# A change to a kernel

A Trainium2 kernel in Tile for eight cores. Each change is traced through the code before it is run; then its result is given, and at the end why.

## The inputs

From the reference program:

~~~python
D_MODEL = 1024
BATCH = 1
SEQ = 1024
DEPTH = 1
CONV_CH = D_MODEL // 2
CONV_K = 3
N_HEADS = 8
HEAD_DIM = (D_MODEL // 2) // N_HEADS
N_KV_HEADS = 2
GQA = N_HEADS // N_KV_HEADS
N_BRANCH = 3
CMP_BLOCK = 32
CMP_STRIDE = 16
CMP_HIDDEN = 256
SEL_BLOCK = 64
SEL_TOP = 16
WINDOW = 512
Q_BLOCK = 128
D_FF = ((8 * D_MODEL // 3 + 255) // 256) * 256
NORM_EPS = 1e-6
kernel_name = "hymba_conv_nsa_alibi_block"
_drawn_inputs = setup_float32
def setup_float32(seed: int = 0) -> dict:
    key = jax.random.key(0)
    ks = jax.random.split(key, 20)
    nrm = jax.random.normal
    d_in = sum(_proj_sizes())
    f = jnp.float32
    return {
        "x": nrm(ks[0], (BATCH, SEQ, D_MODEL), f),
        "norm1_g": 1.0 + 0.1 * nrm(ks[1], (DEPTH, D_MODEL), f),
        "w_in": nrm(ks[2], (DEPTH, D_MODEL, d_in), f) * D_MODEL ** -0.5,
        "conv_w": nrm(ks[3], (DEPTH, CONV_K, CONV_CH), f) * CONV_K ** -0.5,
        "k_cmp_pos": 0.1 * nrm(ks[4], (DEPTH, CMP_BLOCK, HEAD_DIM), f),
        "k_cmp_w1": nrm(ks[5], (DEPTH, CMP_BLOCK * HEAD_DIM, CMP_HIDDEN), f) * (CMP_BLOCK * HEAD_DIM) ** -0.5,
        "k_cmp_w2": nrm(ks[6], (DEPTH, CMP_HIDDEN, HEAD_DIM), f) * CMP_HIDDEN ** -0.5,
        "v_cmp_pos": 0.1 * nrm(ks[7], (DEPTH, CMP_BLOCK, HEAD_DIM), f),
        "v_cmp_w1": nrm(ks[8], (DEPTH, CMP_BLOCK * HEAD_DIM, CMP_HIDDEN), f) * (CMP_BLOCK * HEAD_DIM) ** -0.5,
        "v_cmp_w2": nrm(ks[9], (DEPTH, CMP_HIDDEN, HEAD_DIM), f) * CMP_HIDDEN ** -0.5,
        "gn_conv_g": 1.0 + 0.1 * nrm(ks[10], (DEPTH, CONV_CH), f),
        "gn_nsa_g": 1.0 + 0.1 * nrm(ks[11], (DEPTH, N_HEADS * HEAD_DIM), f),
        "w_out": nrm(ks[12], (DEPTH, CONV_CH + N_HEADS * HEAD_DIM, D_MODEL), f) * (CONV_CH + N_HEADS * HEAD_DIM) ** -0.5,
        "norm2_g": 1.0 + 0.1 * nrm(ks[13], (DEPTH, D_MODEL), f),
        "w_gate": nrm(ks[14], (DEPTH, D_MODEL, D_FF), f) * D_MODEL ** -0.5,
        "w_up": nrm(ks[15], (DEPTH, D_MODEL, D_FF), f) * D_MODEL ** -0.5,
        "w_down": nrm(ks[16], (DEPTH, D_FF, D_MODEL), f) * D_FF ** -0.5,
        "norm_f_g": 1.0 + 0.1 * nrm(ks[17], (D_MODEL,), f),
    }
def setup_float32(seed=0):
    import zlib
    import numpy as np
    out = dict(_drawn_inputs(seed))
    spreads = {}
    factors = {'k_cmp_pos': 8.0}
    for name, (base, spread) in spreads.items():
        noise = np.random.default_rng([zlib.crc32(name.encode()), seed]).standard_normal(out[name].shape)
        drawn = base * np.exp(spread * noise) if base else spread * noise
        out[name] = __import__('jax').numpy.asarray(drawn.astype(out[name].dtype))
    for name, factor in factors.items():
        out[name] = (out[name] * factor).astype(out[name].dtype)
    return out
def setup_inputs():
    return {k: jnp.asarray(v).astype(jnp.bfloat16) for k, v in setup_float32(0).items()}
~~~

## The kernel

This version passes the check below. Parts that the changes do not touch are left out, as marked.

~~~python
import numpy as np
import ml_dtypes
import concourse.bass as bass
from concourse import mybir
from concourse.libnrt import PhysicalAddress
from concourse.masks import make_identity
from concourse.replica_groups import get_dma_mask_from_physical, logical_to_physical_core_id
AF = mybir.ActivationFunctionType
ALU = mybir.AluOpType
AX = mybir.AxisListType
BF = mybir.dt.bfloat16
F32 = mybir.dt.float32
GROUPS = [list(range(8))]
NEG = -1e30
GC = 0.7978845608028654
EPS = 1e-6
def input_shard_spec():
    return {
        "k_cmp_w1": (None, None, ("core_a", "core_b", "hbm")),
        "v_cmp_w1": (None, None, ("core_a", "core_b", "hbm")),
        "w_gate": (None, None, "hbm"),
        "w_up": (None, None, "hbm"),
        "w_down": (None, "hbm", None),
    }
def _to(arm, r):
    base = arm.logical - arm.logical % 8
    phys = logical_to_physical_core_id(base + r, arm.node_id_4)
    mask = get_dma_mask_from_physical(arm.pa.phys, phys)
    return dict(pid=PhysicalAddress.from_phys(phys).pnc, routing_id=arm.pa.rid, dma_engine_mask=mask)
def _landed(arm, senders):
    base = arm.logical - arm.logical % 8
    to = logical_to_physical_core_id(base + arm.logical % 8, arm.node_id_4)
    return sum(bin(get_dma_mask_from_physical(logical_to_physical_core_id(base + r, arm.node_id_4), to)).count("1")
               for r in senders)
def _tables():
    j = np.arange(1024)
    kc = np.stack([np.ones(1024), 32.0 * (j // 32), j % 32, np.ones(1024), np.ones(1024)])
# ... lines 38 to 49 left out
    masks = np.concatenate([mu, mu.T, mw, mw.T, mcq], axis=1)
    hm = np.ones((8, 2))
    hm[0] = 0.0
    c = lambda v: np.ascontiguousarray(v).astype(ml_dtypes.bfloat16)
    return c(kc), c(qc), c(kcc), c(masks), c(mc.T), np.ascontiguousarray(hm).astype(np.float32)
def kernel(tc, ins, outs):
# ... lines 56 to 58 left out
    t_kc = nc.inline_tensor(kc_np, name="t_kc")
    t_qc = nc.inline_tensor(qc_np, name="t_qc")
    t_kcc = nc.inline_tensor(kcc_np, name="t_kcc")
    t_masks = nc.inline_tensor(masks_np, name="t_masks")
    t_mct = nc.inline_tensor(mct_np, name="t_mct")
    t_hm = nc.inline_tensor(hm_np, name="t_hm")
    w_in = ins["w_in"][0].rearrange("(k p) c -> p k c", p=128)
    w_out = ins["w_out"][0].rearrange("(k p) c -> p k c", p=128)
    w_gate = ins["w_gate"][0].rearrange("(k p) c -> p k c", p=128)
    w_up = ins["w_up"][0].rearrange("(k p) c -> p k c", p=128)
    w_down = ins["w_down"][0].rearrange("(k p) c -> p k c", p=128)
    with tc.sbuf_pool(name="sb", bufs=1) as sb, tc.sbuf_pool(name="wk", bufs=2) as wk, \
            tc.psum_pool(name="pp", bufs=2) as pp:
        def ps_a(name, dt=F32, shape=None):
            return pp.tile(shape or [128, 512], dt, name=name, tag="pa", bufs=3)
        def ps_b(name, dt=F32, shape=None):
            return pp.tile(shape or [128, 512], dt, name=name, tag="pb", bufs=2)
        def ps_o(name, dt=F32, shape=None):
            return pp.tile(shape or [128, 512], dt, name=name, tag="po", bufs=1)
        def sml(name, dt=F32, shape=None):
            return pp.tile(shape or [128, 512], dt, name=name, tag="sml", bufs=1)
        def mid(name, dt=F32, shape=None):
            return pp.tile(shape or [128, 512], dt, name=name, tag="mid", bufs=1)
        def wslot(name, tag, shape=None):
            return sb.tile(shape or [128, 8, 512], BF, name=name, tag=tag)
        pid = nc.sync.partition_id()
        def hold(dma, on):
            tc.add_manual_dep(dma.ins, on.ins.name, mybir.DependencyInfo(mybir.DependencyClass.Sync, mybir.DependencyReason.DATA), reason="exchange first")
        x_sb = sb.tile([128, 1024], BF, name="x_sb", tag="t8")
        nc.sync.dma_start(out=x_sb[:], in_=ins["x"][0, bass.ds(pid * 128, 128), :])
        xh = sb.tile([2, 1024], BF, name="xh", tag="t2")
        hoff = nc.sync.snap((pid * 128 + 1022) % 1024)
        nc.sync.dma_start(out=xh[:], in_=ins["x"][0, bass.ds(hoff, 2), :])
        vecs = sb.tile([68, 128], BF, name="vecs")
        nc.scalar.dma_start(out=vecs[0:8, :], in_=ins["norm1_g"].rearrange("o (r f) -> (o r) f", f=128))
        nc.scalar.dma_start(out=vecs[8:16, :], in_=ins["norm2_g"].rearrange("o (r f) -> (o r) f", f=128))
        nc.scalar.dma_start(out=vecs[16:20, :], in_=ins["gn_conv_g"].rearrange("o (r f) -> (o r) f", f=128))
        nc.scalar.dma_start(out=vecs[20:24, :], in_=ins["gn_nsa_g"].rearrange("o (r f) -> (o r) f", f=128))
        nc.scalar.dma_start(out=vecs[24:36, :], in_=ins["conv_w"].rearrange("o k (r f) -> (o k r) f", f=128))
        nc.scalar.dma_start(out=vecs[36:52, :], in_=ins["k_cmp_pos"].rearrange("o (r a) d -> (o r) (a d)", a=2))
        nc.scalar.dma_start(out=vecs[52:68, :], in_=ins["v_cmp_pos"].rearrange("o (r a) d -> (o r) (a d)", a=2))
        hm = sb.tile([2, 1], F32, name="hm")
        nc.sync.dma_start(out=hm[:], in_=t_hm[bass.ds(pid, 1), :].rearrange("o t -> t o"))
        w1 = {}
        wkv = sb.tile([128, 8, 792], BF, name="wkv", tag="B")
        wq = wslot("wq", "A")
        for half in range(2):
            nc.sync.dma_start(out=wkv[:, half * 4:half * 4 + 4], in_=w_in[:, half * 4:half * 4 + 4, 2048:2840])
        for half in range(2):
            nc.sync.dma_start(out=wq[:, half * 4:half * 4 + 4], in_=w_in[:, half * 4:half * 4 + 4, 1536:2048])
        for kind in ("k", "v"):
            w1[kind] = sb.tile([128, 16, 32], BF, name="w1" + kind)
            nc.sync.dma_start(out=w1[kind][:], in_=ins[kind + "_cmp_w1"][0].rearrange("(j p) c -> p j c", p=128))
        qas = {b: sb.tile([69, 1024], BF, name="qa" + b) for b in "swc"}
        kas = {b: sb.tile([69, 1024], BF, name="ka" + b) for b in "sw"}
        kac = sb.tile([69, 63], BF, name="kac")
        for b in "swc":
            nc.sync.dma_start(out=qas[b][65:69, :], in_=t_qc[bass.ds(pid, 1)].rearrange("o r t -> (o r) t"))
            nc.gpsimd.memset(qas[b][64:65, :], 0.0)
        for b in "sw":
            nc.sync.dma_start(out=kas[b][64:69, :], in_=t_kc[:, :])
        nc.sync.dma_start(out=kac[64:69, :], in_=t_kcc[:, :])
        masks = sb.tile([128, 1016], BF, name="masks")
        nc.sync.dma_start(out=masks[:], in_=t_masks[:, :])
        mU, mUT, mW, mWT = (masks[:, i * 128:(i + 1) * 128] for i in range(4))
        mC = masks[:, 512:1016]
        mCT = sb.tile([63, 1024], BF, name="mCT")
        nc.sync.dma_start(out=mCT[:], in_=t_mct[:, :])
        w2 = {}
        for kind in ("k", "v"):
            w2[kind] = sb.tile([32, 8, 64], BF, name="w2" + kind)
            nc.sync.dma_start(out=w2[kind][:], in_=ins[kind + "_cmp_w2"][0].rearrange("(r p) c -> p r c", p=32))
        idt = sb.tile([128, 128], BF, name="idt")
        make_identity(nc, idt[:])
        pv = sml("pv", BF, [128, 68])
        nc.tensor.transpose(pv[:], vecs[:], idt[0:68, 0:68])
        vT = sb.tile([128, 68], F32, name="vT")
        nc.vector.tensor_copy(vT[:], pv[:])
        posT = sb.tile([128, 32], BF, name="posT")
        nc.vector.tensor_copy(posT[:], pv[:, 36:68])
        g1T, g2T, gcT, gnT, cwT = vT[:, 0:8], vT[:, 8:16], vT[:, 16:20], vT[:, 20:24], vT[:, 24:36]
        eps_m = sb.tile([128, 1], F32, name="eps_m")
        nc.vector.memset(eps_m[:], -0.5)
        def rstd(ss, n, width, name):
            ms = sb.tile([n, 1], F32, name=name + "_ms")
            nc.gpsimd.tensor_scalar(ms[:], ss, 1.0 / width, EPS, op0=ALU.mult, op1=ALU.add)
            r = sb.tile([n, 1], F32, name=name + "_r")
            nc.gpsimd.tensor_tensor(r[:], ms[:], eps_m[0:n], op=ALU.pow)
            return r
        junk = sb.tile([128, 1024], BF, name="junk")
        ss1 = sb.tile([128, 1], F32, name="ss1")
        nc.scalar.activation(junk[:], x_sb[:], AF.Square, accum_out=ss1[:])
        r1 = rstd(ss1[:], 128, 1024, "n1")
        ssh = sb.tile([2, 1], F32, name="ssh")
        nc.scalar.activation(junk[0:2], xh[:], AF.Square, accum_out=ssh[:])
        rh = rstd(ssh[:], 2, 1024, "nh")
        rhm = sb.tile([2, 1], F32, name="rhm")
        nc.gpsimd.tensor_tensor(rhm[:], rh[:], hm[:], op=ALU.mult)
        u = sb.tile([128, 1024], BF, name="u", tag="t3")
        nc.vector.tensor_scalar(u[:], x_sb[:], r1[:], None, op0=ALU.mult)
        uh = sb.tile([2, 1024], BF, name="uh", tag="t1")
        nc.vector.tensor_scalar(uh[:], xh[:], rhm[:], None, op0=ALU.mult)
        uT = sb.tile([128, 8, 130], BF, name="uT")
        ptr = ps_a("ptr", BF, [128, 8, 128])
        for k in range(8):
            nc.tensor.transpose(ptr[:, k], u[:, k * 128:(k + 1) * 128], idt[:])
        pth = sml("pth", BF, [128, 8, 2])
        for k in range(8):
            nc.tensor.transpose(pth[:, k], uh[:, k * 128:(k + 1) * 128], idt[0:2, 0:2])
        for hf in range(2):
            ks = slice(hf * 4, hf * 4 + 4)
            nc.vector.tensor_tensor(uT[:, ks, 2:130], ptr[:, ks], g1T[:, ks].unsqueeze(2).to_broadcast([128, 4, 128]), op=ALU.mult)
        nc.vector.tensor_tensor(uT[:, :, 0:2], pth[:], g1T.unsqueeze(2).to_broadcast([128, 8, 2]), op=ALU.mult)
        cb = sb.tile([32, 2], F32, name="cb")
        for ki, kind in enumerate(("k", "v")):
            pb = sml("pb", F32, [32, 1])
            for j in range(16):
                nc.tensor.matmul(pb[:], w1[kind][:, j], posT[:, ki * 16 + j:ki * 16 + j + 1], start=j == 0, stop=j == 15)
            nc.vector.tensor_copy(cb[:, ki:ki + 1], pb[:])
        xoff = [256, 512, 0, 128]
        cx = sb.tile([128, 4, 64], BF, name="cx")
        kx1 = sb.tile([64, 2, 2, 128], BF, name="kx1")
        qx = sb.tile([64, 8, 128], BF, name="qx", tag="t6")
        kx = sb.tile([64, 8, 2, 128], BF, name="kx", tag="t4")
        vx = sb.tile([128, 8, 134], BF, name="vx", tag="t7")
        nc.gpsimd.memset(vx[:], 1.0)
        rhs = lambda k: uT[:, k, 2:130]
        for a in range(4):
            pk = ps_a("pk", F32, [128, 128])
            for k in range(8):
                nc.tensor.matmul(pk[:], wkv[:, k, xoff[a]:xoff[a] + 128], rhs(k), start=k == 0, stop=k == 7)
            for h in range(2):
                hs = slice(h * 64, h * 64 + 64)
                if a < 2:
                    nc.scalar.copy(kx1[:, h, a], pk[hs])
                else:
                    ev = pk[hs].rearrange("p (t e) -> p e t", e=2)
                    nc.vector.tensor_copy(cx[0:64, (a - 2) * 2 + h], ev[:, 0])
                    nc.vector.tensor_copy(cx[64:128, (a - 2) * 2 + h], ev[:, 1])
        ck = sb.tile([128, 4, 8, 64], BF, name="ck", tag="t5")
        ckr = sb.tile([128, 8, 256], BF, name="ckr", tag="t9")
        with tc.collective(replica_groups=GROUPS, shared_outs=[ckr[:]], sems=1, stream="c") as cc:
            (s0,) = cc.sems
            cc.remote_dma_broadcast_einops(ckr[:], cx[:].rearrange("p a t -> p (a t)"), remote_sem=s0, repeat="R p f -> S p R f")
            cc.wait_inc(s0, 16, acquire=[ckr[:]])
        for a in range(4):
            nc.gpsimd.tensor_copy(ck[:, a], ckr[:, :, a * 64:a * 64 + 64])
        for h in range(2):
            nc.gpsimd.tensor_copy(kx[:, 4 * h:4 * h + 4], kx1[:, h].unsqueeze(1).to_broadcast([64, 4, 2, 128]))
        pvn = ps_b("pvn", F32, [128, 512])
        for k in range(8):
            nc.tensor.matmul(pvn[:, 0:128], rhs(k), wkv[:, k, 384:512], start=k == 0, stop=k == 7)
        for k in range(8):
            nc.tensor.matmul(pvn[:, 128:280], rhs(k), wkv[:, k, 640:792], start=k == 0, stop=k == 7)
        for h in range(2):
            for b in range(2):
                nc.vector.tensor_copy(vx[:, 4 * h:4 * h + 4, b * 65:b * 65 + 64],
                                      pvn[:, b * 128 + h * 64:b * 128 + h * 64 + 64].unsqueeze(1).to_broadcast([128, 4, 64]))
        sg = sb.tile([128, 24], F32, name="sg")
        nc.scalar.activation(sg[:], pvn[:, 256:280], AF.Tanh, scale=0.5)
        nc.vector.tensor_scalar(vx[:, :, 130:133], sg[:].rearrange("p (s b) -> p s b", b=3), 0.5, 0.5, op0=ALU.mult, op1=ALU.add)
        for hq in range(2):
            pq = ps_b("pq", F32, [64, 4, 128])
            for s in range(4):
                hd = hq * 4 + s
                for k in range(8):
                    nc.tensor.matmul(pq[:, s], wq[:, k, hd * 64:hd * 64 + 64], rhs(k), start=k == 0, stop=k == 7)
            nc.scalar.activation(qx[:, hq * 4:hq * 4 + 4], pq[:], AF.Copy, scale=0.125)
        vr = sb.tile([128, 8, 134], BF, name="vr")
        rt = lambda ap: ap.rearrange("p (r t) -> p r t", t=128)
        with tc.collective(replica_groups=GROUPS, shared_outs=[vr[:], qas["s"][:], kas["s"][:], kas["w"][:]], sems=4, stream="a") as cc:
            s0, s1, s2, s3 = cc.sems
            P2P = "R p S f -> S p R f"
            cc.remote_dma_broadcast_einops(rt(kas["s"][0:64, :]), kx[:, :, 0], remote_sem=s0, rearrange=P2P)
            cc.remote_dma_broadcast_einops(rt(kas["w"][0:64, :]), kx[:, :, 1], remote_sem=s1, rearrange=P2P)
            cc.remote_dma_broadcast_einops(vr[:], vx[:], remote_sem=s2, rearrange=P2P)
            cc.remote_dma_broadcast_einops(rt(qas["s"][0:64, :]), qx[:], remote_sem=s3, rearrange=P2P)
            cc.wait_inc(s0, 16, acquire=[kas["s"][:]])
            cc.wait_inc(s1, 16, acquire=[kas["w"][:]])
            cc.wait_inc(s2, 16, acquire=[vr[:]])
            cc.wait_inc(s3, 16, acquire=[qas["s"][:]])
        xq = nc.vector.tensor_copy(qas["w"][0:64, :], qas["s"][0:64, :])
        nc.gpsimd.tensor_copy(qas["c"][0:64, :], qas["s"][0:64, :])
        hsb = sb.tile([32, 2, 2, 63], BF, name="hsb")
        ckf = ck[:].rearrange("p a r t -> p a (r t)")
        for ki, kind in enumerate(("k", "v")):
            ph = sml("ph", F32, [32, 2, 63])
            for j in range(16):
                nc.tensor.matmul(ph[:], w1[kind][:, j], ckf[:, ki * 2:ki * 2 + 2, j:j + 497:8], start=j == 0, stop=j == 15)
            hv = wk.tile([32, 2, 63], F32, name="hv")
            nc.scalar.activation(hv[:], ph[:], AF.Identity, bias=cb[:, ki:ki + 1])
            h2 = wk.tile([32, 2, 63], F32, name="h2")
            nc.gpsimd.tensor_tensor(h2[:], hv[:], hv[:], op=ALU.mult)
            h3 = wk.tile([32, 2, 63], F32, name="h3")
            nc.gpsimd.tensor_scalar(h3[:], h2[:], 0.044715, 1.0, op0=ALU.mult, op1=ALU.add)
            h4 = wk.tile([32, 2, 63], F32, name="h4")
            nc.gpsimd.tensor_tensor(h4[:], h3[:], hv[:], op=ALU.mult)
            h5 = wk.tile([32, 2, 63], F32, name="h5")
            nc.scalar.activation(h5[:], h4[:], AF.Tanh, scale=GC)
            nc.vector.scalar_tensor_tensor(hsb[:, :, ki], h5[:], 1.0, hv[:], op0=ALU.add, op1=ALU.mult)
        hx = sb.tile([32, 8, 126], BF, name="hx")
        for h in range(2):
            nc.gpsimd.tensor_copy(hx[:, 4 * h:4 * h + 4], hsb[:, h].rearrange("p k n -> p (k n)").unsqueeze(1).to_broadcast([32, 4, 126]))
        hr = sb.tile([32, 8, 126], BF, name="hr")
# ... lines 263 to 266 left out
        vac = sb.tile([63, 65], BF, name="vac")
# ... lines 268 to 271 left out
        hrx = nc.vector.tensor_scalar(kac[0:64, :], pkc[:], 0.5, None, op0=ALU.mult)
# ... lines 273 to 276 left out
        o_x = sb.tile([128, 2, 8, 64], BF, name="o_x", tag="t6")
        o_acc = sb.tile([128, 8, 64], F32, name="o_acc", tag="t2")
        gcol = {"s": 131, "w": 132, "c": 130}
        vcol = {"s": 0, "w": 65}
        def add_group(i0, b, po, mode):
            isl = slice(i0, i0 + 4)
            rec = wk.tile([128, 4], F32, name="rec", bufs=4)
            if b == "c":
                den = wk.tile([128, 4], F32, name="den", bufs=2)
# ... lines 286 to 289 left out
            cf = wk.tile([128, 4], F32, name="cf", bufs=4)
# ... lines 291 to 294 left out
            else:
                tmp = wk.tile([128, 4, 64], F32, name="tmp", bufs=2)
# ... lines 297 to 299 left out
                else:
                    for e in range(2):
                        for t in range(2):
                            nc.vector.tensor_tensor(o_x[:, t, i0 + e:i0 + 4:2], tmp[:, t::2], o_acc[:, i0 + t:i0 + 4:2], op=ALU.add)
        def put_max(b, i, nm):
            pr = sml("pr", F32, [65, 128])
            nc.tensor.matmul(pr[64:65, :], nm, idt[:], start=True, stop=True)
            nc.scalar.copy(qas[b][64:65, i * 128:(i + 1) * 128], pr[64:65, :])
        def keys(b, i):
            return list(range(0 if b == "s" else max(0, i - 4), i + 1))
        maxes = {}
        probs = {}
        def stage_a(b, i):
# ... lines 313 to 316 left out
            nm = wk.tile([128, 1], BF, name="nm", bufs=6)
            part = wk.tile([128, 2], F32, name="part", bufs=4) if nch > 1 else None
# ... lines 319 to 337 left out
        def stage_b(b, i):
# ... lines 339 to 341 left out
            pe = wk.tile([128, 1024], BF, name="pe", tag="b2", bufs=6)
            probs[b, i] = pe
            for c in range(0, len(js), 4):
                jc = js[c:c + 4]
                pt = ps_b("pt")
                for jj, j in enumerate(jc):
                    em = mUT if j == i else (mWT if (b == "w" and j == i - 4) else None)
                    dst = pt[:, jj * 128:(jj + 1) * 128]
                    nc.tensor.matmul(dst, kas[b][:, j * 128:(j + 1) * 128], qt, start=True, stop=em is None)
                    if em is not None:
                        nc.tensor.matmul(dst, idt[:], em, start=False, stop=True)
                nc.scalar.activation(pe[:, c * 128:(c + len(jc)) * 128], pt[:, 0:len(jc) * 128], AF.Exp)
        def stage_c(b, i, po):
            js = keys(b, i)
            pe = probs[b, i]
            for jj, j in enumerate(js):
                nc.tensor.matmul(po[:, i % 4], pe[:, jj * 128:(jj + 1) * 128], vr[:, j, vcol[b]:vcol[b] + 65],
                                 start=jj == 0, stop=jj == len(js) - 1)
        wc = {}
        for ci, nm_ in enumerate(("cc", "ch", "cb")):
            wc[nm_] = wslot("w" + nm_, "CDE"[ci])
            c0 = {"cb": 0, "cc": 512, "ch": 1024}[nm_]
            d_ = nc.sync.dma_start(out=wc[nm_][:], in_=w_in[:, :, c0:c0 + 512])
            hold(d_, xq if ci < 2 else hrx)
        woc = wslot("woc", "F", [128, 4, 1024])
        nc.sync.dma_start(out=woc[:], in_=w_out[:, 0:4])
        won = wslot("won", "G", [128, 4, 1024])
        nc.sync.dma_start(out=won[:], in_=w_out[:, 4:8])
        x2 = sb.tile([128, 2, 1024], BF, name="x2")
        nc.sync.dma_start(out=x2[:], in_=ins["x"][0, bass.ds((pid // 2) * 256, 256), :].rearrange("(s p) d -> p s d", p=128))
        wgt = sb.tile([128, 8, 1408], BF, name="wgt")
        wut = sb.tile([128, 8, 1408], BF, name="wut")
        wds = [sb.tile([128, 4, 1024], BF, name="wd0", tag="A"), sb.tile([128, 4, 1024], BF, name="wd1", tag="B")]
        gf = sb.tile([128, 1024], BF, name="gf", tag="t3")
        ffn_loads = []
        for c0, cw in ((0, 512), (512, 512), (1024, 384)):
            for wt, wsrc in ((wgt, w_gate), (wut, w_up)):
                ffn_loads.append(nc.sync.dma_start(out=wt[:, :, c0:c0 + cw], in_=wsrc[:, :, c0:c0 + cw]))
        for f0 in (0, 4):
            ffn_loads.append(nc.sync.dma_start(out=wds[f0 // 4][:], in_=w_down[:, f0:f0 + 4]))
        ffn_loads.append(nc.sync.dma_start(out=gf[:], in_=ins["norm_f_g"][:].partition_broadcast(128)))
        yg = sb.tile([128, 4, 128], BF, name="yg")
        ysq = sb.tile([128, 4, 128], BF, name="ysq")
        def conv_tile(c):
            pc = mid("pc", F32, [128, 390])
            for bi, nm_ in enumerate(("cc", "ch", "cb")):
                for k in range(8):
                    nc.tensor.matmul(pc[:, bi * 130:bi * 130 + 130], wc[nm_][:, k, c * 128:(c + 1) * 128], uT[:, k, :], start=k == 0, stop=k == 7)
            ccs = wk.tile([128, 390], F32, name="ccs", tag="b2", bufs=6)
            nc.scalar.copy(ccs[:], pc[:, 0:390])
            uu = wk.tile([128, 130], F32, name="uu")
            nc.gpsimd.tensor_tensor(uu[:], ccs[:, 0:130], ccs[:, 130:260], op=ALU.mult)
            t0 = wk.tile([128, 3, 128], F32, name="t0", tag="b2", bufs=6)
            for q in range(3):
                nc.gpsimd.tensor_scalar(t0[:, q], uu[:, q:q + 128], cwT[:, 4 * q + c:4 * q + c + 1], None, op0=ALU.mult)
            t1 = wk.tile([128, 128], F32, name="t1")
            nc.gpsimd.tensor_tensor(t1[:], t0[:, 0], t0[:, 1], op=ALU.add)
            t2 = wk.tile([128, 128], F32, name="t2")
            nc.gpsimd.tensor_tensor(t2[:], t1[:], t0[:, 2], op=ALU.add)
            y = wk.tile([128, 128], F32, name="y")
            nc.gpsimd.tensor_tensor(y[:], t2[:], ccs[:, 262:390], op=ALU.mult)
            nc.gpsimd.tensor_tensor(ysq[:, c], y[:], y[:], op=ALU.mult)
            nc.gpsimd.tensor_scalar(yg[:, c], y[:], gcT[:, c:c + 1], None, op0=ALU.mult)
        ones = sb.tile([128, 1], BF, name="ones")
        nc.vector.memset(ones[:], 1.0)
        co = sb.tile([128, 1024], BF, name="co", tag="t1")
        def conv_out():
            pss = sml("pss", F32, [128, 1])
            for c in range(4):
                nc.tensor.matmul(pss[:], ysq[:, c], ones[:], start=c == 0, stop=c == 3)
            ssc = sb.tile([128, 1], F32, name="ssc")
            nc.scalar.copy(ssc[:], pss[:])
            rc = rstd(ssc[:], 128, 512, "nc")
            for d in range(2):
                pco = mid("pco")
                for c in range(4):
                    nc.tensor.matmul(pco[:], yg[:, c], woc[:, c, d * 512:(d + 1) * 512], start=c == 0, stop=c == 3)
                nc.scalar.activation(co[:, d * 512:(d + 1) * 512], pco[:], AF.Copy, scale=rc[:])
        def cmp_branch():
# ... lines 421 to 424 left out
            mxc = sb.tile([128, 8], F32, name="mxc")
            nc.vector.tensor_reduce(mxc[:], psc[:].rearrange("p (i n) -> p i n", n=63), axis=AX.X, op=ALU.max)
            nmc = sb.tile([128, 8], BF, name="nmc")
            nc.vector.tensor_scalar(nmc[:], mxc[:], -1e29, -1.0, op0=ALU.max, op1=ALU.mult)
            pec = sb.tile([63, 1024], BF, name="pec", tag="t8")
# ... lines 430 to 446 left out
        pos_ = {}
        def do_c(n):
            b, i = units[n]
            if n % 4 == 0:
                pos_[n // 4] = ps_o("po", F32, [128, 4, 65])
            stage_c(b, i, pos_[n // 4])
            if n % 4 == 3:
                add_group(i // 4 * 4, b, pos_[n // 4], "first" if n < 4 or 8 <= n < 12 else ("mid" if n < 8 else "last"))
        LA = 2
# ... lines 456 to 470 left out
        o_r = sb.tile([128, 2, 8, 64], BF, name="o_r", tag="t7")
        co2 = sb.tile([128, 2, 1024], BF, name="co2", tag="t4")
# ... lines 473 to 483 left out
        hb = sb.tile([128, 2, 1024], F32, name="hb", tag="E")
        nc.gpsimd.tensor_tensor(hb[:], co2[:], x2[:], op=ALU.add)
        ov = o_r[:].rearrange("p s r f -> p s (r f)")
        h = sb.tile([128, 2, 1024], F32, name="h", tag="F")
        u2T = sb.tile([128, 8, 256], BF, name="u2T", tag="t5")
        def out_proj(t):
            ssn = sb.tile([128, 1], F32, name=f"ssn{t}")
            nc.scalar.activation(junk[:, 0:512], ov[:, t], AF.Square, accum_out=ssn[:])
            rn = rstd(ssn[:], 128, 512, f"nn{t}")
            pot = ps_o("pot", BF, [128, 4, 128])
            for c in range(4):
                nc.tensor.transpose(pot[:, c], ov[:, t, c * 128:(c + 1) * 128], idt[:])
            oT = wk.tile([128, 4, 128], BF, name="oT")
            nc.vector.tensor_tensor(oT[:], pot[:], gnT.unsqueeze(2).to_broadcast([128, 4, 128]), op=ALU.mult)
            ss2 = sb.tile([128, 2], F32, name=f"ss2{t}")
            for d in range(2):
                ds_ = slice(d * 512, (d + 1) * 512)
                pno = ps_b("pno")
                for c in range(4):
                    nc.tensor.matmul(pno[:], oT[:, c], won[:, c, ds_], start=c == 0, stop=c == 3)
                nc.vector.scalar_tensor_tensor(h[:, t, ds_], pno[:], rn[:], hb[:, t, ds_], op0=ALU.mult, op1=ALU.add)
                nc.scalar.activation(junk[:, ds_], h[:, t, ds_], AF.Square, accum_out=ss2[:, d:d + 1])
            ss2s = sb.tile([128, 1], F32, name=f"ss2s{t}")
            nc.gpsimd.tensor_tensor(ss2s[:], ss2[:, 0:1], ss2[:, 1:2], op=ALU.add)
            r2 = rstd(ss2s[:], 128, 1024, f"n2{t}")
            u2 = wk.tile([128, 1024], BF, name="u2", tag="b2", bufs=6)
            nc.vector.tensor_scalar(u2[:], h[:, t], r2[:], None, op0=ALU.mult)
            pu2 = ps_o("pu2", BF, [128, 8, 128])
            for k in range(8):
                nc.tensor.transpose(pu2[:, k], u2[:, k * 128:(k + 1) * 128], idt[:])
            for hf in range(2):
                ks = slice(hf * 4, hf * 4 + 4)
                nc.vector.tensor_tensor(u2T[:, ks, t * 128:(t + 1) * 128], pu2[:, ks], g2T[:, ks].unsqueeze(2).to_broadcast([128, 4, 128]), op=ALU.mult)
        act = sb.tile([128, 11, 256], BF, name="act")
        def gate_up(t):
            tk = slice(t * 128, t * 128 + 128)
            for f0, nf in ((0, 4), (4, 4), (8, 3)):
                cw = nf * 128
                pg = ps_a("pg")
                pu = ps_b("pu")
                for dst, wt in ((pg, wgt), (pu, wut)):
                    for f in range(nf):
                        for k in range(8):
                            nc.tensor.matmul(dst[:, f * 128:(f + 1) * 128], wt[:, k, (f0 + f) * 128:(f0 + f + 1) * 128], u2T[:, k, tk], start=k == 0, stop=k == 7)
                th = wk.tile([128, 512], F32, name="th", tag="b2", bufs=6)
                nc.scalar.activation(th[:, 0:cw], pg[:, 0:cw], AF.Tanh, scale=0.5)
                sl_ = wk.tile([128, 512], F32, name="sl_", tag="b2", bufs=6)
                nc.vector.scalar_tensor_tensor(sl_[:, 0:cw], th[:, 0:cw], 1.0, pg[:, 0:cw], op0=ALU.add, op1=ALU.mult)
                nc.vector.tensor_tensor(act[:, f0:f0 + nf, tk], sl_[:, 0:cw].rearrange("p (a b) -> p a b", b=128),
                                        pu[:, 0:cw].rearrange("p (a b) -> p a b", b=128), op=ALU.mult)
        gots = sb.tile([128, 2, 1024], BF, name="gots", tag="t9")
        def down(t):
            mine = wk.tile([128, 1024], F32, name="mine", tag="f4", bufs=2)
            part = wk.tile([128, 1024], BF, name="part_dn", tag="b2", bufs=6)
            got = gots[:, t]
            tk = slice(t * 128, t * 128 + 128)
            pds = [sml("pd"), mid("pd2")]
            for d in range(2):
                ds_ = slice(d * 512, (d + 1) * 512)
                for f in range(11):
                    nc.tensor.matmul(pds[d][:], act[:, f, tk], wds[f // 4][:, f % 4, ds_], start=f == 0, stop=f == 10)
                nc.scalar.activation(part[:, ds_], pds[d][:], AF.Copy, scale=0.5)
                nc.vector.scalar_tensor_tensor(mine[:, ds_], pds[d][:], 0.5, h[:, t, ds_], op0=ALU.mult, op1=ALU.add)
            with tc.collective(replica_groups=GROUPS, shared_outs=[got], sems=1, stream=f"d{t}") as cc:
                (s0,) = cc.sems
                for arm in tc.SwitchCoreId([mybir.EngineType.Pool], n=256):
                    cc.remote_dma(got, part[:], remote_sem=s0, **_to(arm, arm.logical % 8 ^ 1))
                cc.wait_inc(s0, 16, acquire=[got])
            return mine, got
        def finish(t, mine, got):
            hf_ = wk.tile([128, 1024], F32, name="hf_", tag="f4", bufs=2)
            ss3 = sb.tile([128, 2], F32, name=f"ss3{t}")
# ... lines 556 to 559 left out
            ss3s = sb.tile([128, 1], F32, name=f"ss3s{t}")
            nc.gpsimd.tensor_tensor(ss3s[:], ss3[:, 0:1], ss3[:, 1:2], op=ALU.add)
            r3 = rstd(ss3s[:], 128, 1024, f"n3{t}")
            fin = wk.tile([128, 1024], BF, name="fin", tag="b2", bufs=6)
            nc.vector.scalar_tensor_tensor(fin[:], hf_[:], r3[:], gf[:], op0=ALU.mult, op1=ALU.mult)
            allo = allos[t]
            with tc.collective(replica_groups=GROUPS, shared_outs=[allo[:]], sems=1, stream=f"g{t}") as cc:
                (s0,) = cc.sems
                for arm in tc.SwitchCoreId([mybir.EngineType.Pool], n=256):
                    r = arm.logical % 8
                    if r % 2 == t:
                        cc.remote_dma(allo[:, r // 2], fin[:], remote_sem=s0, **_to(arm, 0))
                    else:
                        cc.wait_entry_barrier(synchronizes=[allo[:]])
                    if r == 0:
                        cc.wait_inc(s0, _landed(arm, range(t, 8, 2)), acquire=[allo[:]])
            nc.sync.dma_start(out=out[0].rearrange("(r s p) f -> s p r f", p=128, s=2)[t], in_=allo[:])
        allos = [sb.tile([128, 4, 1024], BF, name=f"allo{t}", tag="CD"[t]) for t in range(2)]
        for t in range(2):
            nc.gpsimd.memset(allos[t][:], 0.0)
        out_proj(0)
        out_proj(1)
        wds.append(sb.tile([128, 4, 1024], BF, name="wd2", tag="G"))
        nc.sync.dma_start(out=wds[2][:, 0:3], in_=w_down[:, 8:11])
        gate_up(0)
        mg = down(0)
        gate_up(1)
# ... lines 587 to 590 left out
~~~

## The check

Each version is built for the chip and then run in the instruction-level simulator with its race detector on. The run must end, and the outputs must be finite and agree with the reference within bounds. A version can fail by a data race, a semaphore race, a deadlock, NaN or inf, wrong values, a read of memory that it has not written, or a refusal by the build. The simulator fills memory that was never written with NaN and refuses most reads of bytes that still belong to an earlier tile. Tile gives a tile its slot at its first write; tiles of one tag take their slots in the order in which the code first writes them, while other ready work may be reordered; a deadlock over slots is found when the kernel is built. The race detector takes semaphore waits and drains, with what follows from them, as order. Queue order serves between TensorE's matmuls and transposes, except in the row-tile case below; on another engine it does not order a compute instruction's write after an earlier compute instruction's read, whatever the distance. It also counts as data races, when nothing orders them, two engines on one PSUM bank and 32-partition quadrant, reads included; two matmuls from different row tiles of one tiling mode into one bank and quadrant; and two Pool instructions in which different Q7 cores both read or both write the same 16 partitions, the cores being counted from each operand's start partition. A wait on an engine's compute instruction covers its earlier compute instructions. Most reads of SBUF or PSUM bytes last written under another tensor's name are refused, padding included.

## Change 1, to the kernel above

~~~diff
--- before.py
+++ after.py
@@ -82,13 +82,35 @@
         def wslot(name, tag, shape=None):
             return sb.tile(shape or [128, 8, 512], BF, name=name, tag=tag)
         pid = nc.sync.partition_id()
-        def hold(dma, on):
-            tc.add_manual_dep(dma.ins, on.ins.name, mybir.DependencyInfo(mybir.DependencyClass.Sync, mybir.DependencyReason.DATA), reason="exchange first")
+        DC, DR = mybir.DependencyClass, mybir.DependencyReason
+        def hold(ins_, on, cls=DC.Sync):
+            tc.add_manual_dep(ins_.ins, on.ins.name, mybir.DependencyInfo(cls, DR.DATA), reason="load order")
+        last_load = []
+        def ld(dst, src, on=None):
+            d = nc.sync.dma_start(out=dst, in_=src)
+            if last_load:
+                hold(d, last_load[-1], DC.NoSync)
+            if on is not None:
+                hold(d, on)
+            last_load.append(d)
+            return d
+        warm = sb.tile([128, 512], BF, name="warm")
+        nc.vector.memset(warm[:], 0.0)
+        wact = sb.tile([128, 1], F32, name="wact")
+        nc.scalar.activation(wact[:], warm[:, 0:1], AF.Exp)
         x_sb = sb.tile([128, 1024], BF, name="x_sb", tag="t8")
-        nc.sync.dma_start(out=x_sb[:], in_=ins["x"][0, bass.ds(pid * 128, 128), :])
+        ld(x_sb[:], ins["x"][0, bass.ds(pid * 128, 128), :])
+        wkv = sb.tile([128, 8, 792], BF, name="wkv", tag="B")
+        wq = wslot("wq", "A")
+        for half in range(2):
+            ld(wkv[:, half * 4:half * 4 + 4], w_in[:, half * 4:half * 4 + 4, 2048:2840])
         xh = sb.tile([2, 1024], BF, name="xh", tag="t2")
         hoff = nc.sync.snap((pid * 128 + 1022) % 1024)
-        nc.sync.dma_start(out=xh[:], in_=ins["x"][0, bass.ds(hoff, 2), :])
+        ld(xh[:], ins["x"][0, bass.ds(hoff, 2), :])
+        hm = sb.tile([2, 1], F32, name="hm")
+        ld(hm[:], t_hm[bass.ds(pid, 1), :].rearrange("o t -> t o"))
+        for half in range(2):
+            ld(wq[:, half * 4:half * 4 + 4], w_in[:, half * 4:half * 4 + 4, 1536:2048])
         vecs = sb.tile([68, 128], BF, name="vecs")
         nc.scalar.dma_start(out=vecs[0:8, :], in_=ins["norm1_g"].rearrange("o (r f) -> (o r) f", f=128))
         nc.scalar.dma_start(out=vecs[8:16, :], in_=ins["norm2_g"].rearrange("o (r f) -> (o r) f", f=128))
@@ -97,39 +119,22 @@
         nc.scalar.dma_start(out=vecs[24:36, :], in_=ins["conv_w"].rearrange("o k (r f) -> (o k r) f", f=128))
         nc.scalar.dma_start(out=vecs[36:52, :], in_=ins["k_cmp_pos"].rearrange("o (r a) d -> (o r) (a d)", a=2))
         nc.scalar.dma_start(out=vecs[52:68, :], in_=ins["v_cmp_pos"].rearrange("o (r a) d -> (o r) (a d)", a=2))
-        hm = sb.tile([2, 1], F32, name="hm")
-        nc.sync.dma_start(out=hm[:], in_=t_hm[bass.ds(pid, 1), :].rearrange("o t -> t o"))
-        w1 = {}
-        wkv = sb.tile([128, 8, 792], BF, name="wkv", tag="B")
-        wq = wslot("wq", "A")
-        for half in range(2):
-            nc.sync.dma_start(out=wkv[:, half * 4:half * 4 + 4], in_=w_in[:, half * 4:half * 4 + 4, 2048:2840])
-        for half in range(2):
-            nc.sync.dma_start(out=wq[:, half * 4:half * 4 + 4], in_=w_in[:, half * 4:half * 4 + 4, 1536:2048])
-        for kind in ("k", "v"):
-            w1[kind] = sb.tile([128, 16, 32], BF, name="w1" + kind)
-            nc.sync.dma_start(out=w1[kind][:], in_=ins[kind + "_cmp_w1"][0].rearrange("(j p) c -> p j c", p=128))
+        w1 = {kind: sb.tile([128, 16, 32], BF, name="w1" + kind) for kind in ("k", "v")}
         qas = {b: sb.tile([69, 1024], BF, name="qa" + b) for b in "swc"}
         kas = {b: sb.tile([69, 1024], BF, name="ka" + b) for b in "sw"}
         kac = sb.tile([69, 63], BF, name="kac")
-        for b in "swc":
-            nc.sync.dma_start(out=qas[b][65:69, :], in_=t_qc[bass.ds(pid, 1)].rearrange("o r t -> (o r) t"))
-            nc.gpsimd.memset(qas[b][64:65, :], 0.0)
-        for b in "sw":
-            nc.sync.dma_start(out=kas[b][64:69, :], in_=t_kc[:, :])
-        nc.sync.dma_start(out=kac[64:69, :], in_=t_kcc[:, :])
         masks = sb.tile([128, 1016], BF, name="masks")
-        nc.sync.dma_start(out=masks[:], in_=t_masks[:, :])
         mU, mUT, mW, mWT = (masks[:, i * 128:(i + 1) * 128] for i in range(4))
         mC = masks[:, 512:1016]
         mCT = sb.tile([63, 1024], BF, name="mCT")
-        nc.sync.dma_start(out=mCT[:], in_=t_mct[:, :])
-        w2 = {}
-        for kind in ("k", "v"):
-            w2[kind] = sb.tile([32, 8, 64], BF, name="w2" + kind)
-            nc.sync.dma_start(out=w2[kind][:], in_=ins[kind + "_cmp_w2"][0].rearrange("(r p) c -> p r c", p=32))
+        w2 = {kind: sb.tile([32, 8, 64], BF, name="w2" + kind) for kind in ("k", "v")}
         idt = sb.tile([128, 128], BF, name="idt")
         make_identity(nc, idt[:])
+        for b in "swc":
+            nc.gpsimd.memset(qas[b][64:65, :], 0.0)
+        wps = mid("wps")
+        for _ in range(26):
+            nc.tensor.matmul(wps[:, 0:256], warm[:, 0:128], warm[:, 0:256], start=True, stop=True)
         pv = sml("pv", BF, [128, 68])
         nc.tensor.transpose(pv[:], vecs[:], idt[0:68, 0:68])
         vT = sb.tile([128, 68], F32, name="vT")
@@ -149,52 +154,52 @@
         ss1 = sb.tile([128, 1], F32, name="ss1")
         nc.scalar.activation(junk[:], x_sb[:], AF.Square, accum_out=ss1[:])
         r1 = rstd(ss1[:], 128, 1024, "n1")
-        ssh = sb.tile([2, 1], F32, name="ssh")
-        nc.scalar.activation(junk[0:2], xh[:], AF.Square, accum_out=ssh[:])
-        rh = rstd(ssh[:], 2, 1024, "nh")
-        rhm = sb.tile([2, 1], F32, name="rhm")
-        nc.gpsimd.tensor_tensor(rhm[:], rh[:], hm[:], op=ALU.mult)
         u = sb.tile([128, 1024], BF, name="u", tag="t3")
         nc.vector.tensor_scalar(u[:], x_sb[:], r1[:], None, op0=ALU.mult)
-        uh = sb.tile([2, 1024], BF, name="uh", tag="t1")
-        nc.vector.tensor_scalar(uh[:], xh[:], rhm[:], None, op0=ALU.mult)
         uT = sb.tile([128, 8, 130], BF, name="uT")
         ptr = ps_a("ptr", BF, [128, 8, 128])
         for k in range(8):
             nc.tensor.transpose(ptr[:, k], u[:, k * 128:(k + 1) * 128], idt[:])
-        pth = sml("pth", BF, [128, 8, 2])
-        for k in range(8):
-            nc.tensor.transpose(pth[:, k], uh[:, k * 128:(k + 1) * 128], idt[0:2, 0:2])
-        for hf in range(2):
-            ks = slice(hf * 4, hf * 4 + 4)
-            nc.vector.tensor_tensor(uT[:, ks, 2:130], ptr[:, ks], g1T[:, ks].unsqueeze(2).to_broadcast([128, 4, 128]), op=ALU.mult)
-        nc.vector.tensor_tensor(uT[:, :, 0:2], pth[:], g1T.unsqueeze(2).to_broadcast([128, 8, 2]), op=ALU.mult)
-        cb = sb.tile([32, 2], F32, name="cb")
-        for ki, kind in enumerate(("k", "v")):
-            pb = sml("pb", F32, [32, 1])
-            for j in range(16):
-                nc.tensor.matmul(pb[:], w1[kind][:, j], posT[:, ki * 16 + j:ki * 16 + j + 1], start=j == 0, stop=j == 15)
-            nc.vector.tensor_copy(cb[:, ki:ki + 1], pb[:])
+        nc.vector.tensor_tensor(uT[:, 0:4, 2:130], ptr[:, 0:4], g1T[:, 0:4].unsqueeze(2).to_broadcast([128, 4, 128]), op=ALU.mult)
+        for k in range(4, 8):
+            nc.scalar.activation(uT[:, k, 2:130], ptr[:, k], AF.Copy, scale=g1T[:, k:k + 1])
+        def halo():
+            ssh = sb.tile([2, 1], F32, name="ssh")
+            nc.scalar.activation(junk[0:2], xh[:], AF.Square, accum_out=ssh[:])
+            rh = rstd(ssh[:], 2, 1024, "nh")
+            rhm = sb.tile([2, 1], F32, name="rhm")
+            nc.gpsimd.tensor_tensor(rhm[:], rh[:], hm[:], op=ALU.mult)
+            uh = sb.tile([2, 1024], BF, name="uh", tag="t1")
+            nc.vector.tensor_scalar(uh[:], xh[:], rhm[:], None, op0=ALU.mult)
+            pth = sml("pth", BF, [128, 8, 2])
+            for k in range(8):
+                nc.tensor.transpose(pth[:, k], uh[:, k * 128:(k + 1) * 128], idt[0:2, 0:2])
+            nc.vector.tensor_tensor(uT[:, :, 0:2], pth[:], g1T.unsqueeze(2).to_broadcast([128, 8, 2]), op=ALU.mult)
         xoff = [256, 512, 0, 128]
         cx = sb.tile([128, 4, 64], BF, name="cx")
-        kx1 = sb.tile([64, 2, 2, 128], BF, name="kx1")
         qx = sb.tile([64, 8, 128], BF, name="qx", tag="t6")
         kx = sb.tile([64, 8, 2, 128], BF, name="kx", tag="t4")
         vx = sb.tile([128, 8, 134], BF, name="vx", tag="t7")
         nc.gpsimd.memset(vx[:], 1.0)
         rhs = lambda k: uT[:, k, 2:130]
-        for a in range(4):
+        for a in (2, 3, 0, 1):
             pk = ps_a("pk", F32, [128, 128])
             for k in range(8):
                 nc.tensor.matmul(pk[:], wkv[:, k, xoff[a]:xoff[a] + 128], rhs(k), start=k == 0, stop=k == 7)
             for h in range(2):
                 hs = slice(h * 64, h * 64 + 64)
                 if a < 2:
-                    nc.scalar.copy(kx1[:, h, a], pk[hs])
+                    src = pk[hs].unsqueeze(1).to_broadcast([64, 4, 128])
+                    if h:
+                        nc.vector.tensor_copy(kx[:, 4:8, a], src)
+                    else:
+                        nc.scalar.copy(kx[:, 0:4, a], src)
                 else:
                     ev = pk[hs].rearrange("p (t e) -> p e t", e=2)
                     nc.vector.tensor_copy(cx[0:64, (a - 2) * 2 + h], ev[:, 0])
-                    nc.vector.tensor_copy(cx[64:128, (a - 2) * 2 + h], ev[:, 1])
+                    cxe = nc.scalar.copy(cx[64:128, (a - 2) * 2 + h], ev[:, 1])
+        for kind in ("k", "v"):
+            ld(w1[kind][:], ins[kind + "_cmp_w1"][0].rearrange("(j p) c -> p j c", p=128), on=cxe)
         ck = sb.tile([128, 4, 8, 64], BF, name="ck", tag="t5")
         ckr = sb.tile([128, 8, 256], BF, name="ckr", tag="t9")
         with tc.collective(replica_groups=GROUPS, shared_outs=[ckr[:]], sems=1, stream="c") as cc:
@@ -203,8 +208,6 @@
             cc.wait_inc(s0, 16, acquire=[ckr[:]])
         for a in range(4):
             nc.gpsimd.tensor_copy(ck[:, a], ckr[:, :, a * 64:a * 64 + 64])
-        for h in range(2):
-            nc.gpsimd.tensor_copy(kx[:, 4 * h:4 * h + 4], kx1[:, h].unsqueeze(1).to_broadcast([64, 4, 2, 128]))
         pvn = ps_b("pvn", F32, [128, 512])
         for k in range(8):
             nc.tensor.matmul(pvn[:, 0:128], rhs(k), wkv[:, k, 384:512], start=k == 0, stop=k == 7)
@@ -217,13 +220,21 @@
         sg = sb.tile([128, 24], F32, name="sg")
         nc.scalar.activation(sg[:], pvn[:, 256:280], AF.Tanh, scale=0.5)
         nc.vector.tensor_scalar(vx[:, :, 130:133], sg[:].rearrange("p (s b) -> p s b", b=3), 0.5, 0.5, op0=ALU.mult, op1=ALU.add)
-        for hq in range(2):
-            pq = ps_b("pq", F32, [64, 4, 128])
-            for s in range(4):
-                hd = hq * 4 + s
-                for k in range(8):
-                    nc.tensor.matmul(pq[:, s], wq[:, k, hd * 64:hd * 64 + 64], rhs(k), start=k == 0, stop=k == 7)
-            nc.scalar.activation(qx[:, hq * 4:hq * 4 + 4], pq[:], AF.Copy, scale=0.125)
+        pq = ps_b("pq", F32, [128, 4, 128])
+        for s in range(4):
+            for k in range(8):
+                nc.tensor.matmul(pq[:, s], wq[:, k, s * 128:s * 128 + 128], rhs(k), start=k == 0, stop=k == 7)
+        nc.vector.tensor_scalar(qx[:, 1::2], pq[64:128], 0.125, None, op0=ALU.mult)
+        qxe = nc.scalar.activation(qx[:, 0::2], pq[0:64], AF.Copy, scale=0.125)
+        for b in "swc":
+            ld(qas[b][65:69, :], t_qc[bass.ds(pid, 1)].rearrange("o r t -> (o r) t"), on=qxe)
+        for b in "sw":
+            ld(kas[b][64:69, :], t_kc[:, :])
+        ld(kac[64:69, :], t_kcc[:, :])
+        ld(masks[:], t_masks[:, :])
+        ld(mCT[:], t_mct[:, :])
+        for kind in ("k", "v"):
+            ld(w2[kind][:], ins[kind + "_cmp_w2"][0].rearrange("(r p) c -> p r c", p=32))
         vr = sb.tile([128, 8, 134], BF, name="vr")
         rt = lambda ap: ap.rearrange("p (r t) -> p r t", t=128)
         with tc.collective(replica_groups=GROUPS, shared_outs=[vr[:], qas["s"][:], kas["s"][:], kas["w"][:]], sems=4, stream="a") as cc:
@@ -239,6 +250,13 @@
             cc.wait_inc(s3, 16, acquire=[qas["s"][:]])
         xq = nc.vector.tensor_copy(qas["w"][0:64, :], qas["s"][0:64, :])
         nc.gpsimd.tensor_copy(qas["c"][0:64, :], qas["s"][0:64, :])
+        halo()
+        cb = sb.tile([32, 2], F32, name="cb")
+        for ki, kind in enumerate(("k", "v")):
+            pb = sml("pb", F32, [32, 1])
+            for j in range(16):
+                nc.tensor.matmul(pb[:], w1[kind][:, j], posT[:, ki * 16 + j:ki * 16 + j + 1], start=j == 0, stop=j == 15)
+            nc.vector.tensor_copy(cb[:, ki:ki + 1], pb[:])
         hsb = sb.tile([32, 2, 2, 63], BF, name="hsb")
         ckf = ck[:].rearrange("p a r t -> p a (r t)")
         for ki, kind in enumerate(("k", "v")):
@@ -361,25 +379,20 @@
         for ci, nm_ in enumerate(("cc", "ch", "cb")):
             wc[nm_] = wslot("w" + nm_, "CDE"[ci])
             c0 = {"cb": 0, "cc": 512, "ch": 1024}[nm_]
-            d_ = nc.sync.dma_start(out=wc[nm_][:], in_=w_in[:, :, c0:c0 + 512])
-            hold(d_, xq if ci < 2 else hrx)
+            ld(wc[nm_][:], w_in[:, :, c0:c0 + 512], on={0: xq, 2: hrx}.get(ci))
         woc = wslot("woc", "F", [128, 4, 1024])
-        nc.sync.dma_start(out=woc[:], in_=w_out[:, 0:4])
+        ld(woc[:], w_out[:, 0:4])
         won = wslot("won", "G", [128, 4, 1024])
-        nc.sync.dma_start(out=won[:], in_=w_out[:, 4:8])
+        ld(won[:], w_out[:, 4:8])
         x2 = sb.tile([128, 2, 1024], BF, name="x2")
-        nc.sync.dma_start(out=x2[:], in_=ins["x"][0, bass.ds((pid // 2) * 256, 256), :].rearrange("(s p) d -> p s d", p=128))
+        ld(x2[:], ins["x"][0, bass.ds((pid // 2) * 256, 256), :].rearrange("(s p) d -> p s d", p=128))
         wgt = sb.tile([128, 8, 1408], BF, name="wgt")
         wut = sb.tile([128, 8, 1408], BF, name="wut")
         wds = [sb.tile([128, 4, 1024], BF, name="wd0", tag="A"), sb.tile([128, 4, 1024], BF, name="wd1", tag="B")]
         gf = sb.tile([128, 1024], BF, name="gf", tag="t3")
-        ffn_loads = []
-        for c0, cw in ((0, 512), (512, 512), (1024, 384)):
+        for c0, cw in ((0, 512), (512, 512)):
             for wt, wsrc in ((wgt, w_gate), (wut, w_up)):
-                ffn_loads.append(nc.sync.dma_start(out=wt[:, :, c0:c0 + cw], in_=wsrc[:, :, c0:c0 + cw]))
-        for f0 in (0, 4):
-            ffn_loads.append(nc.sync.dma_start(out=wds[f0 // 4][:], in_=w_down[:, f0:f0 + 4]))
-        ffn_loads.append(nc.sync.dma_start(out=gf[:], in_=ins["norm_f_g"][:].partition_broadcast(128)))
+                ld(wt[:, :, c0:c0 + cw], wsrc[:, :, c0:c0 + cw])
         yg = sb.tile([128, 4, 128], BF, name="yg")
         ysq = sb.tile([128, 4, 128], BF, name="ysq")
         def conv_tile(c):
@@ -488,7 +501,7 @@
         u2T = sb.tile([128, 8, 256], BF, name="u2T", tag="t5")
         def out_proj(t):
             ssn = sb.tile([128, 1], F32, name=f"ssn{t}")
-            nc.scalar.activation(junk[:, 0:512], ov[:, t], AF.Square, accum_out=ssn[:])
+            sq = nc.scalar.activation(junk[:, 0:512], ov[:, t], AF.Square, accum_out=ssn[:])
             rn = rstd(ssn[:], 128, 512, f"nn{t}")
             pot = ps_o("pot", BF, [128, 4, 128])
             for c in range(4):
@@ -514,6 +527,7 @@
             for hf in range(2):
                 ks = slice(hf * 4, hf * 4 + 4)
                 nc.vector.tensor_tensor(u2T[:, ks, t * 128:(t + 1) * 128], pu2[:, ks], g2T[:, ks].unsqueeze(2).to_broadcast([128, 4, 128]), op=ALU.mult)
+            return sq
         act = sb.tile([128, 11, 256], BF, name="act")
         def gate_up(t):
             tk = slice(t * 128, t * 128 + 128)
@@ -575,12 +589,14 @@
                         cc.wait_inc(s0, _landed(arm, range(t, 8, 2)), acquire=[allo[:]])
             nc.sync.dma_start(out=out[0].rearrange("(r s p) f -> s p r f", p=128, s=2)[t], in_=allo[:])
         allos = [sb.tile([128, 4, 1024], BF, name=f"allo{t}", tag="CD"[t]) for t in range(2)]
-        for t in range(2):
-            nc.gpsimd.memset(allos[t][:], 0.0)
         out_proj(0)
-        out_proj(1)
+        got_o = out_proj(1)
+        for wt, wsrc in ((wgt, w_gate), (wut, w_up)):
+            ld(wt[:, :, 1024:1408], wsrc[:, :, 1024:1408], on=got_o)
         wds.append(sb.tile([128, 4, 1024], BF, name="wd2", tag="G"))
-        nc.sync.dma_start(out=wds[2][:, 0:3], in_=w_down[:, 8:11])
+        for q in range(3):
+            ld(wds[q][:, 0:min(4, 11 - 4 * q)], w_down[:, 4 * q:min(11, 4 * q + 4)])
+        ld(gf[:], ins["norm_f_g"][:].partition_broadcast(128))
         gate_up(0)
         mg = down(0)
         gate_up(1)
~~~

### Trace

1. Hunks in order.
 - `hold` gains a class argument; `ld` chains sync-queue loads with NoSync edges. `warm` [128,512] and `wact` [128,1] are new SBUF.
 - The x, wkv, xh, hm and wq loads are reordered. Loads of w1, qas/kas/kac constants, masks, mCT and w2 leave the head. The memsets of qas row 64 move after `make_identity`.
 - `wps` (tag "mid") takes 26 matmuls that nothing reads.
 - The halo work becomes `halo()`. The uT evacuation is split between VectorE and ScalarE. `pb`/`cb` move later.
 - `kx1` goes; kx is written directly from pk. The a order becomes 2, 3, 0, 1. w1 loads wait on `cxe`.
 - pq becomes one [128,4,128] tile; constant loads wait on `qxe`.
 - `halo()` and `cb` come after collective "a".
 - Late weight loads go through `ld`; `ffn_loads` goes; the wgt/wut tails, wds and gf load after `out_proj(1)`, on `got_o`.
 - The memsets of `allos[0]` and `allos[1]` (tags C, D) are removed.

2. Can the load chain deadlock? The waits are w1 on `cxe`, qas on `qxe`, wcc on `xq`, wcb on `hrx`, and the wgt and wut tails on `got_o`. `cxe` needs x, wkv and vecs (scalar queue), all issued earlier. `qxe` needs wq, earlier. `xq` follows collective "a", whose inputs kx, vx, qx need nothing later in the chain. `hrx` needs w1, w2 and the constants, all ahead of wcc. `got_o` needs attention, conv, woc, won and x2, which precede it; the first 1024 columns of wgt and wut have fresh space. `wds[0]` takes tag A after wq, `wds[1]` takes B after wkv, `wds[2]` takes G after won, and gf takes t3 after u; each earlier reader is upstream of the gate. No cycle appears in the printed lines.

3. Warm-up: `nc.vector.memset(warm[:], 0.0)` writes all 512 columns before the matmuls read 0:128 and 0:256 and `wact` reads column 0. `wps` is [128,512] F32, one 2 KiB bank, first in tag "mid"; `pc` follows in that slot. The 26 overwrites are all TensorE from one full tile, so queue order serves. `kx1` freed 1024 bytes per partition and `warm` takes 1024, leaving only the small `wact`; no space sum is needed.

4. uT: VectorE reads `ptr[:, 0:4]`, ScalarE reads `ptr[:, k]` for k = 4..7 with `scale=g1T[:, k:k + 1]`, an F32 [128,1] operand, legal. The BF ptr is 8*128*2 = 2048 bytes, one bank, so both engines meet there on all quadrants. Is that a PSUM conflict? They touch one tensor, and Tile serializes same-bank pairs of two engines within a tensor. uT columns 2:130 are complete for k = 0..7.

5. kx: for a = 0, h = 0, `nc.scalar.copy(kx[:, 0:4, a], src)` has both sides [64,4,128]; for h = 1 VectorE fills 4:8 from pk[64:128]. Through a = 1 every kx element is written, the same values the old kx1 copies gave. For a = 2 and 3, cx indices 0..3 get even tokens on 0:64 and odd on 64:128, as before. The broadcast is a read with step 0, which closes it.

6. pq: s = 0 takes wq columns 0:128, heads 0 and 1; s = 3 takes 384:512, heads 6 and 7. `qx[:, 1::2]` from pq[64:128] receives heads 1, 3, 5, 7 and `qx[:, 0::2]` from pq[0:64] heads 0, 2, 4, 6, both times 0.125. The halves lie in different quadrants, and four s slices of 128 fp32 fill one bank. Each accumulation group closes before the next starts, so a bit clear by `start` hurts no open group.

7. `halo()` writes uT[:, :, 0:2]; the projections use `rhs(k)` = columns 2:130, and only `conv_tile` reads column 0 and 1, written later in the code. The tag "sml" order is then pv, pth, pb, pb, ph, consistent with use. uh (t1) precedes co, xh (t2) precedes o_acc. `cb` is written before `bias=cb[:, ki:ki + 1]`. The moved constants land in rows 64 and 65 up, disjoint from the exchange's rows 0:64, and precede the stages that read them.

8. wds: q = 0 and 1 load 4 slices, q = 2 loads min(4, 3) = 3, w_down 8:11. `down` uses f = 0..10, so `wds[2]` index at most 2. Written before read.

9. allos: the removed lines were `nc.gpsimd.memset(allos[t][:], 0.0)`. Who writes allo now? In `finish`, `cc.remote_dma(allo[:, r // 2], fin[:], ..., **_to(arm, 0))` targets core 0 only. For t = 0 the senders are r = 0, 2, 4, 6 to slices 0..3; for t = 1, r = 1, 3, 5, 7 to slices 0..3. On core 0 all four slices arrive, and `if r == 0: cc.wait_inc(...)` acquires them.

10. Do cores 1 to 7 read allo? `nc.sync.dma_start(out=out[0]...[t], in_=allo[:])` stands outside the `SwitchCoreId` loop and under no condition, so every core reads the whole [128,4,1024]. On core 1 with t = 0 the arm runs only `cc.wait_entry_barrier(synchronizes=[allo[:]])`, which orders but carries no bytes. On core 2 the remote DMA writes core 0's memory, not its own. No printed line writes allo on cores 1 to 7.

11. What lies there? Tag C held `wcc` and tag D held `wch`, each 8*512*2 = 8192 bytes per partition; allo is 4*1024*2 = 8192. The bytes were last written under another tensor's name. The check refuses such a read. Does `shared_outs=[allo[:]]` rescue it? It declares the tile as a destination, but no transfer lands on those cores. The old memset was the only local writer.

12. Left out in part: `_tables`, `add_group`, `cmp_branch`, `finish`, `stage_a`, `stage_b`; the finish lines about allo are printed. No earlier fault was found. The load reordering, PSUM sharing and moved halo all close. The forecast is that the run reaches the output DMA and that a core other than 0 is refused its read of allo, which still holds wcc or wch data; this holds on every schedule.

Verdict before the run: it reads memory that it has not written, or goes out of bounds (chance of passing: 8 in 100).

### Result

The version read memory that it had not written, or went out of bounds.

~~~text
concourse.bass_interp.WorkerFailure: Worker process crashed during simulation: 8 (exit code 1)
Worker 8 raised RuntimeError: Attempt to read data for sbuf tensor allo0_1730 (id: 176) accessed memory that's potentially conflicting with
- wcc_503 (line 83, id: 66)
~~~

## Trying a fix

Steps 10 and 11 found this fault. The message shows only allo0 over wcc, tag C; allo1 over wch, tag D, is the same slip. A repair must supply local bytes on every core before the unconditional output DMA, so both deleted memsets return.

~~~diff
--- before.py
+++ after.py
@@ -590,4 +590,6 @@
             nc.sync.dma_start(out=out[0].rearrange("(r s p) f -> s p r f", p=128, s=2)[t], in_=allo[:])
         allos = [sb.tile([128, 4, 1024], BF, name=f"allo{t}", tag="CD"[t]) for t in range(2)]
+        for t in range(2):
+            nc.gpsimd.memset(allos[t][:], 0.0)
         out_proj(0)
         got_o = out_proj(1)
~~~

Each memset writes its whole tile once the convolution's reads of wcc and wch have ended, and the collective follows it on core 0, as in the passing kernel. No space is added. The memsets wait on nothing in the late load chain, so no slot cycle arises. The remaining risk is a fault in the left-out lines, or in the output values, that the refused read hid; that weighs little. Chance of passing: 88 in 100.

The patched version passed the check.

The run confirms that the restored memsets cure the refused read in the simulator; the patched version was not run on a chip. The patch gives up the removal of the memsets and keeps the rest. The forecast's "A repair must supply local bytes on every core" is too strict: core 0 receives all four slices of each tile, and a core that does not run the store needs no bytes for it. Putting the store under a core 0 condition is therefore another repair, untested. The forecast's "The memsets wait on nothing in the late load chain" is false: they wait for readers of `wcc` and `wch`, which `ld` loads, the first on `xq`.

## Why change 1 failed

The rule is the check's: most reads of SBUF or PSUM bytes last written under another tensor's name are refused, here the output DMA's, and a declared destination or a wait carries no bytes. Before the change, `nc.gpsimd.memset(allos[t][:], 0.0)` gave cores 1 to 7 defined filler, not a result. Without it a chip would likely store stale weights there, which was not run; whether that harms depends on the use of those stores.

The trace in hindsight. The forecast was right, and steps 9 to 11 decided it. Step 2 is false where it says of the late loads "each earlier reader is upstream of the gate": `got_o` is the first Square of `out_proj(1)`, and the `pno` matmuls there read `won` after it. What holds `wds[2]` back is the release of slot G, and those matmuls need none of the gated loads, so no cycle follows. The pass of the patched version bears out the conclusions on the load chain, PSUM sharing and halo in the simulator only. The recounted sizes stand: 1024 bytes for `kx1` and `warm`, 8192 for `wcc` and `allo`.

To carry over. When a change drops a memset or another local write of a tile filled by remote DMA, check for each core who writes the tile locally, and whether the read after the collective runs on cores that receive nothing.
